# A change to a kernel

A Trainium2 kernel in Tile. Each change is traced through the code before it is run; then its result is given, and at the end why.

## The inputs

From the reference program:

~~~python
D_MODEL = 1024
BATCH = 1
SEQ = 1024
DEPTH = 1
LRU_WIDTH = D_MODEL
LRU_HEADS = 16
LRU_BLOCK = LRU_WIDTH // LRU_HEADS
CONV_WIDTH = 4
CONV_LEFT = 2
RGLRU_C = 8.0
N_DIR = 2
N_HEADS = 16
N_KV_HEADS = 4
HEAD_DIM = 64
GROUP = N_HEADS // N_KV_HEADS
WINDOW = 128
BLOCK = 128
D_FF = ((8 * D_MODEL // 3 + 255) // 256) * 256
N_BRANCH = 2
Q_W = N_HEADS * HEAD_DIM
KV_W = N_KV_HEADS * HEAD_DIM
IN_W = 2 * LRU_WIDTH + Q_W + 2 * KV_W + N_BRANCH * D_MODEL
EPS = 1e-6
NEG_INF = -1e30
kernel_name = "hybrid_rglru_swa_gated_encoder"
_drawn_inputs = setup_inputs
def setup_inputs(seed: int = 0) -> dict:
    key = jax.random.key(seed)
    ks = jax.random.split(key, 20)
    f32 = jnp.float32
    x = jax.random.normal(ks[0], (BATCH, SEQ, D_MODEL), f32)
    norm_mix_g = 1.0 + 0.05 * jax.random.normal(ks[1], (DEPTH, D_MODEL), f32)
    w_in = jax.random.normal(ks[2], (DEPTH, D_MODEL, IN_W), f32) * D_MODEL ** -0.5
    b_gate = 0.01 * jax.random.normal(ks[3], (DEPTH, N_BRANCH * D_MODEL), f32)
    conv_w = jax.random.normal(ks[4], (DEPTH, CONV_WIDTH, LRU_WIDTH), f32) * CONV_WIDTH ** -0.5
    conv_b = 0.01 * jax.random.normal(ks[5], (DEPTH, LRU_WIDTH), f32)
    u = jax.random.uniform(ks[6], (DEPTH, N_DIR, LRU_WIDTH), f32, minval=0.9, maxval=0.999)
    p = u ** (1.0 / RGLRU_C)
    lru_lambda = jnp.log(p) - jnp.log1p(-p)
    lru_wa = jax.random.normal(ks[7], (DEPTH, N_DIR, LRU_HEADS, LRU_BLOCK, LRU_BLOCK), f32) * LRU_BLOCK ** -0.5
    lru_ba = 0.01 * jax.random.normal(ks[8], (DEPTH, N_DIR, LRU_WIDTH), f32)
    lru_wx = jax.random.normal(ks[9], (DEPTH, N_DIR, LRU_HEADS, LRU_BLOCK, LRU_BLOCK), f32) * LRU_BLOCK ** -0.5
    lru_bx = 0.01 * jax.random.normal(ks[10], (DEPTH, N_DIR, LRU_WIDTH), f32)
    attn_sink = 0.5 * jax.random.normal(ks[11], (DEPTH, N_HEADS), f32)
    w_out = jax.random.normal(ks[12], (DEPTH, D_MODEL, D_MODEL), f32) * D_MODEL ** -0.5
    norm_ffn_g = 1.0 + 0.05 * jax.random.normal(ks[13], (DEPTH, D_MODEL), f32)
    w_ffn_in = jax.random.normal(ks[14], (DEPTH, D_MODEL, 2 * D_FF), f32) * D_MODEL ** -0.5
    w_ffn_out = jax.random.normal(ks[15], (DEPTH, D_FF, D_MODEL), f32) * D_FF ** -0.5
    norm_final_g = 1.0 + 0.05 * jax.random.normal(ks[16], (D_MODEL,), f32)
    return {"x": x, "norm_mix_g": norm_mix_g, "w_in": w_in, "b_gate": b_gate,
            "conv_w": conv_w, "conv_b": conv_b, "lru_lambda": lru_lambda,
            "lru_wa": lru_wa, "lru_ba": lru_ba, "lru_wx": lru_wx, "lru_bx": lru_bx,
            "attn_sink": attn_sink, "w_out": w_out, "norm_ffn_g": norm_ffn_g,
            "w_ffn_in": w_ffn_in, "w_ffn_out": w_ffn_out, "norm_final_g": norm_final_g}
def setup_inputs(seed=0):
    import zlib
    import numpy as np
    out = dict(_drawn_inputs(seed))
    spreads = {}
    factors = {'b_gate': 40.222, 'lru_ba': 64.0, 'lru_bx': 50.899, 'attn_sink': 5.651}
    for name, (base, spread) in spreads.items():
        noise = np.random.default_rng([zlib.crc32(name.encode()), seed]).standard_normal(out[name].shape)
        drawn = base * np.exp(spread * noise) if base else spread * noise
        out[name] = __import__('jax').numpy.asarray(drawn.astype(out[name].dtype))
    for name, factor in factors.items():
        out[name] = (out[name] * factor).astype(out[name].dtype)
    return out
~~~

## The kernel

This version passes the check below. Parts that the changes do not touch are left out, as marked.

~~~python
from contextlib import ExitStack
from heapq import heappop, heappush
from itertools import count
import concourse.bass as bass
import concourse.tile as tile
from concourse import mybir
from concourse._compat import with_exitstack
from concourse.masks import make_identity
F32 = mybir.dt.float32
F32R = mybir.dt.float32r
AF = mybir.ActivationFunctionType
ALU = mybir.AluOpType
PSUM = bass.MemoryType.PSUM
P = 128
S = 1024
D = 1024
KD = D // P
NT = S // P
H = 16
HKV = 4
HD = 64
DFF = 2816
NFF = DFF // P
EPS = 1e-6
C_RG = 8.0
@with_exitstack
def kernel_body(
    ctx: ExitStack,
    tc: tile.TileContext,
    x: bass.AP,
# ... lines 31 to 43 left out
    w_ffn_in: bass.AP,
    w_ffn_out: bass.AP,
    norm_final_g: bass.AP,
    out: bass.AP,
):
    nc = tc.nc
    act, dve, pool, pe = nc.scalar, nc.vector, nc.gpsimd, nc.tensor
    dma = nc.sync.dma_start
    ctx.enter_context(tc.manual_schedule(engines={mybir.EngineType.PE}))
    const = ctx.enter_context(tc.tile_pool(name="const", bufs=1))
    xp = ctx.enter_context(tc.tile_pool(name="xp", bufs=2 * KD))
    kmp = ctx.enter_context(tc.tile_pool(name="kmp", bufs=10))
    wp = ctx.enter_context(tc.tile_pool(name="wp", bufs=3))
    qup = ctx.enter_context(tc.tile_pool(name="qup", bufs=4))
    psA = ctx.enter_context(tc.tile_pool(name="psA", bufs=2, space=PSUM))
    def xtile(name, dt=F32R):
        return xp.tile([P, S], dt, name=name, tag="x")
    def kmtile(name, dt):
        return kmp.tile([P, S], dt, name=name, tag="km")
    def qutile(name, dt=F32):
        return qup.tile([P, S], dt, name=name, tag="qu")
    def ptile():
        return psA.tile([P, 512], F32, name="pa", tag="pa")
    clock = [0.0]
    waiting = []
    serial = count()
    def mm(o, lhsT, rhs, start, stop):
        pe.matmul(o, lhsT, rhs, start=start, stop=stop, skip_group_check=True)
        clock[0] += rhs.shape[-1] * 0.00042
    def tr(o, i):
        pe.transpose(o, i, ident)
        clock[0] += 0.11
    def spawn(gen, delay=0.0):
        heappush(waiting, (clock[0] + delay, next(serial), gen))
    def resume():
        at, _, gen = heappop(waiting)
        clock[0] = max(clock[0], at)
        try:
            spawn(gen, next(gen))
        except StopIteration:
            pass
    def run_due():
        while waiting and waiting[0][0] <= clock[0]:
            resume()
    def drain(flag):
        while not flag():
            resume()
    splits = {}
    prep = {"hi": "pool", "lo": "pool"}
    def to_hi(eng, o, i):
        if eng == "act":
            act.activation(o, i, AF.Copy)
        elif eng == "dve":
            dve.tensor_copy(o, i)
        else:
            pool.tensor_scalar(out=o, in0=i, scalar1=1.0, scalar2=1.0, op0=ALU.mult, op1=ALU.mult)
    def to_lo(eng, o, i, hi):
        (dve if eng == "dve" else pool).tensor_tensor(out=o, in0=i, in1=hi.bitcast(F32), op=ALU.subtract)
    def split_weight(key, src, view, hi_tile, lo_tile):
        raw = wp.tile([P, S], F32, name="wraw", tag="wraw", bufs=2)
        dma(raw.rearrange("p (k n) -> p k n", k=KD) if view == "col" else raw, src)
        to_hi(prep["hi"], hi_tile, raw)
        to_lo(prep["lo"], lo_tile, raw, hi_tile)
        splits[key] = (hi_tile, lo_tile)
    def ring(key, src, view):
        hi = wp.tile([P, S], F32R, name="whi", tag="whi")
        lo = wp.tile([P, S], F32R, name="wlo", tag="wlo")
        split_weight(key, src, view, hi, lo)
    def cols(w, o):
        return w[0, :, o:o + P].rearrange("(k p) n -> p k n", p=P)
# ... lines 114 to 119 left out
    for c in range(KD):
        if c + 1 < KD:
            stream.append((("q", c + 1), cols(w_in, 2048 + (c + 1) * P), "col"))
        stream.append((("zb", c), cols(w_in, 4608 + c * P), "col"))
    order = [("g", 0), ("za", 0), ("u", 0), ("g", 1), ("u", 1), ("za", 1)]
    for c in range(2, KD):
        order += [("u", c), ("g", c), ("za", c)]
    base = {"u": 0, "g": 1024, "za": 3584}
    for w, c in order:
        stream.append(((w, c), cols(w_in, base[w] + c * P), "col"))
    for h in range(2):
        for c in range(KD):
            stream.append((("wo", h, c), w_out[0, c * P:(c + 1) * P, :], "row"))
    stream_index = {k: i for i, (k, _, _) in enumerate(stream)}
    pos = [0]
    def fetch_weights(upto):
        while pos[0] < len(stream) and pos[0] <= upto:
            ring(*stream[pos[0]])
            pos[0] += 1
    def weight(key, ahead=2):
        fetch_weights(stream_index[key] + ahead)
        return splits[key]
    def half_product(key, n, xh, xl, o):
        hi, lo = weight(key)
        hi = hi.rearrange("p (k n) -> p k n", k=KD)
        lo = lo.rearrange("p (k n) -> p k n", k=KD)
        sl = slice(n * 512, (n + 1) * 512)
        for k in range(KD):
            mm(o, hi[:, k, :], xh[k][:, sl], k == 0, False)
            mm(o, hi[:, k, :], xl[k][:, sl], False, False)
            mm(o, lo[:, k, :], xh[k][:, sl], False, k == KD - 1)
            yield
    def project(key, xh, xl, evac):
        for n in range(2):
            ps = ptile()
            yield from half_product(key, n, xh, xl, ps)
            evac(n, slice(n * 512, (n + 1) * 512), ps)
    ident = const.tile([P, P], F32, name="ident")
    make_identity(nc, ident)
    eps_t = const.tile([P, 1], F32, name="eps_t")
    pool.memset(eps_t, EPS)
    pv = const.tile([P, P], F32, name="pv")
    NPAR = 120
    sink = const.tile([P, H], F32, name="sink")
    nsink = const.tile([P, H], F32, name="nsink")
    sp4 = const.tile([P, 16], F32, name="sp4")
    spm8 = const.tile([P, 16], F32, name="spm8")
    hbg = const.tile([P, KD], F32, name="hbg")
    lt = [const.tile([P, 16], F32, name=f"lt{i}") for i in range(4)]
    def g_mix(k):
        return pv[:, k:k + 1]
    def g_ffn(k):
        return pv[:, 8 + k:9 + k]
    def bg(c):
        return pv[:, 16 + c:17 + c]
    def cw(k, c):
        return pv[:, 32 + k * 8 + c:33 + k * 8 + c]
    def cb(c):
        return pv[:, 64 + c:65 + c]
    def gb(t, d, c):
        o = (88, 104)[t] + d * 8 + c
        return pv[:, o:o + 1]
    stat = const.tile([P, 4 * NT], F32, name="stat")
    rstd = const.tile([P, 3 * NT], F32, name="rstd")
    last_sqrt = [None]
    def rms_scale(src, junk, i):
        a = stat[:, i:i + 1]
        r = rstd[:, i:i + 1]
        act.activation(junk, src, AF.Square, accum_out=a)
        last_sqrt[0] = act.activation(r, a, AF.Sqrt, bias=eps_t, scale=1.0 / D).ins
        dve.reciprocal(r, r)
        return r
    def transpose_split(tiles, col, g, ps, xh, xl):
        for j, t in enumerate(tiles):
            tr(ps[:, j * P:(j + 1) * P], t[:, col * P:(col + 1) * P])
        act.activation(xh, ps, AF.Copy, scale=g)
        dve.scalar_tensor_tensor(out=xl, in0=ps, scalar=g, in1=xh.bitcast(F32),
                                 op0=ALU.mult, op1=ALU.subtract)
    def woven(prods, transposes):
        lead = 3
        for k in range(lead):
            transposes(k)
        for k, _ in enumerate(prods):
            if k + lead < KD:
                transposes(k + lead)
            yield
# ... lines 206 to 210 left out
        def f(n, sl, ps):
            for a in range(2):
                kv = 2 * j + a
                if n == 0:
                    Kh[kv] = kmtile(f"kh{kv}", F32R)
                    Kl[kv] = kmtile(f"kl{kv}", F32R)
                src = ps[a * HD:(a + 1) * HD, :]
                for b in range(2):
                    rows = slice(b * HD, (b + 1) * HD)
                    act.activation(Kh[kv][rows, sl], src, AF.Copy)
                    dve.tensor_tensor(out=Kl[kv][rows, sl], in0=src, in1=Kh[kv][rows, sl].bitcast(F32),
                                      op=ALU.subtract)
        return f
    def startup():
        with tc.tile_pool(name="p0", bufs=1) as p0, tc.tile_pool(name="ps0", bufs=1, space=PSUM) as ps0:
            act.activation(stat[:, 4 * NT - 1:4 * NT], eps_t, AF.Sqrt)
            prow = p0.tile([P, P], F32, name="prow", tag="prow")
# ... lines 228 to 238 left out
            for t in range(NT):
                a = p0.tile([P, D], F32, name="xt", tag="xt", bufs=NT)
# ... lines 241 to 247 left out
            pps = ps0.tile([P, 512], F32, name="pps", tag="pps")
            pe.transpose(pps[:, 0:NPAR], prow[0:NPAR, :], ident[0:NPAR, 0:NPAR])
            dve.tensor_copy(pv[:, 0:NPAR], pps[:, 0:NPAR])
            def norm(hf):
                for t in range(4 * hf, 4 * hf + 4):
                    junk = p0.tile([P, D], F32, name="junk", tag="junk", bufs=2)
                    r = rms_scale(xt[t], junk, t)
                    dve.tensor_scalar(out=xt[t], in0=xt[t], scalar1=r, scalar2=None, op0=ALU.mult)
            def transposes(hf):
                sl = slice(hf * 512, hf * 512 + 512)
                def f(k):
                    ps = ps0.tile([P, 512], F32, name="trp", tag="trp", bufs=4)
                    transpose_split(xt[4 * hf:4 * hf + 4], k, g_mix(k), ps, xh[k][:, sl], xl[k][:, sl])
                return f
# ... lines 262 to 271 left out
        e, z, z2, po = lt
        act.activation(e, lam, AF.Abs)
        act.activation(e, e, AF.Exp, scale=-1.0)
# ... lines 275 to 287 left out
    HEAD_TIME = 18.0
    Q = {}
    sB = {}
    att = {"done": 0, "scored": 0, "gated": 0}
    def attention_setup(st):
        p1 = st.enter_context(tc.tile_pool(name="p1", bufs=1))
        psB = st.enter_context(tc.tile_pool(name="ps1", bufs=1, space=PSUM))
        absd = p1.tile([P, 384], F32, name="absd")
        V = p1.tile([P, NT, HKV, 2 * HD], F32R, name="V")
# ... lines 297 to 308 left out
    def attention(p1, psB, absd, V):
        def small(tag):
            return p1.tile([P, 4], F32, name=tag, tag=tag, bufs=4)
        def half(tag, bufs, dt=F32):
            return p1.tile([P, 512], dt, name=tag, tag=tag, bufs=bufs)
        def bank(tag):
            return psB.tile([P, 512], F32, name=tag, tag=tag, bufs=2)
        def evac_v(j):
            def turn(n, vf):
                yield 2.0
                pt = bank("pt")
                for i in range(4):
                    tr(pt[:, i * P:(i + 1) * P], vf[:, i * P:(i + 1) * P])
                pv4 = pt.rearrange("p (b k d) -> p b k d", b=4, k=2)
                vh = V[:, n * 4:n * 4 + 4, 2 * j:2 * j + 2, 0:HD]
                vl = V[:, n * 4:n * 4 + 4, 2 * j:2 * j + 2, HD:2 * HD]
                for kk in range(2):
                    act.activation(vh[:, :, kk, :], pv4[:, :, kk, :], AF.Copy)
                    dve.tensor_tensor(out=vl[:, :, kk, :], in0=pv4[:, :, kk, :],
                                      in1=vh[:, :, kk, :].bitcast(F32), op=ALU.subtract)
            def f(n, sl, ps):
                vf = half("tmp", 2)
                act.activation(vf, ps, AF.Copy)
                spawn(turn(n, vf))
            return f
        def evac_q(c):
            def f(n, sl, ps):
                for a in range(2):
                    if n == 0:
                        drain(lambda: att["scored"] >= 2 * (c - 1))
                        Q[c, a] = qutile("q", F32R)
                    q = Q[c, a]
                    src = ps[a * HD:(a + 1) * HD, :]
                    act.activation(q[0:HD, sl], src, AF.Copy, scale=HD ** -0.5)
                    dve.scalar_tensor_tensor(out=q[HD:P, sl], in0=src, scalar=HD ** -0.5,
                                             in1=q[0:HD, sl].bitcast(F32), op0=ALU.mult, op1=ALU.subtract)
                if n == 1:
                    if c == 0:
                        spawn(heads(), 3.0)
                    Q[c] = clock[0] + 3.0
            return f
        def evac_zb(c):
            def f(n, sl, ps):
                drain(lambda: att["gated"] >= 2 * c + n - 2)
                s = half("sB", 3)
                act.activation(s, ps, AF.Tanh, bias=hbg[:, c:c + 1], scale=0.5)
                sB[c, n] = s
            return f
        def heads():
            start = clock[0]
            for h in range(H):
# ... lines 360 to 362 left out
                bias = p1.tile([P, 384], F32, name="bias", tag="bias", bufs=2)
# ... lines 364 to 369 left out
        def scores(h, bias, prob):
# ... lines 371 to 373 left out
            for hf in range(2):
                mx, nm, sm, es = small("mx"), small("nm"), small("sm"), small("es")
                part = []
                for j in range(4):
# ... lines 378 to 384 left out
                    s = p1.tile([P, 384], F32, name="s", tag="s", bufs=10)
# ... lines 386 to 405 left out
        def values(h, prob):
# ... lines 407 to 411 left out
            def product(kb, ph, pl, q0, n):
                if kb in (3, 4):
                    parts = ((0, 256, 0, 256), (1, 0, 256, 256))
                else:
                    parts = ((q0 // 4, (q0 % 4) * P, 0, n),)
                for i, m in enumerate((ph, pl)):
                    for b, dst, so, w in parts:
                        first = i == 0 and (kb == 0 or (kb == 3 and b == 1))
                        if first:
                            yp[b] = bank("yp")
                        mm(yp[b][:, dst:dst + w], V[:, kb, kv, :], m[:, so:so + w], first,
                           i == 1 and ((kb == 4 and b == 0) or kb == 7))
                if kb in (4, 7):
                    finish(0 if kb == 4 else 1)
            def finish(b):
                if a == 0 and b == 0:
                    mB.append(kmtile(f"y{c}", F32))
                y = mB[c][:, b * 512:(b + 1) * 512]
                tmp = half("tmp", 2)
                act.activation(tmp[rows, :], yp[b][other, :], AF.Copy)
                dve.tensor_tensor(out=y[rows, :], in0=yp[b][rows, :], in1=tmp[rows, :], op=ALU.add)
                if a == 1:
                    att[c, b] = True
                    spawn(gate(c, b))
# ... lines 436 to 463 left out
        def gate(c, b):
            while (c, b) not in sB:
                yield 0.5
            y = mB[c][:, b * 512:(b + 1) * 512]
            dve.scalar_tensor_tensor(out=y, in0=sB.pop((c, b)), scalar=1.0, in1=y, op0=ALU.add, op1=ALU.mult)
            att["gated"] += 1
# ... lines 470 to 472 left out
    def evac_u(c):
        ps = gs.pop(("u", c))
        uc = qutile("uc")
        act.activation(uc, ps, AF.Identity, bias=cb(c), scale=cw(2, c))
        for k in (0, 1, 3):
            sh = k - 2
            lo, hi = max(0, -sh), min(S, S - sh)
            dve.scalar_tensor_tensor(out=uc[:, lo:hi], in0=ps[:, lo + sh:hi + sh], scalar=cw(k, c),
                                     in1=uc[:, lo:hi], op0=ALU.mult, op1=ALU.add)
        gs["uc", c] = uc
    def evac_g(c):
        def f(n, sl, ps):
            if n == 0:
                gs["g", c] = qutile("gg")
            act.activation(gs["g", c][:, sl], ps, AF.Gelu_apprx_tanh)
        return f
    def evac_za(c):
        def f(n, sl, ps):
            if n == 0:
                gs["za", c] = qutile("sA")
            act.activation(gs["za", c][:, sl], ps, AF.Sigmoid, bias=bg(c))
            if n == 1:
                g = gs["g", c]
                pool.tensor_tensor(out=g, in0=g, in1=gs.pop(("za", c)), op=ALU.mult)
                gs["ga", c] = g
        return f
    def lru_chunk(p2, psB, graw, c):
        def t2(tag, bufs=1, dt=F32):
            return p2.tile([P, S], dt, name=tag, tag=tag, bufs=bufs)
# ... lines 502 to 505 left out
        gh = p2.tile([P, 4, P], F32R, name="gh", tag="gh", bufs=2)
        gl = p2.tile([P, 4, P], F32R, name="gl", tag="gl", bufs=2)
# ... lines 508 to 515 left out
        for d in range(2):
            for t in range(2):
                gp = psB.tile([P, S], F32, name="gp", tag="gp", bufs=2)
# ... lines 519 to 542 left out
        for d in range(2):
# ... lines 544 to 551 left out
            hs.append(r)
        dve.tensor_tensor(out=hs[0], in0=hs[0], in1=hs[1], op=ALU.add)
        while ("ga", c) not in gs:
            yield 0.5
        g = gs.pop(("ga", c))
        dve.tensor_tensor(out=g, in0=g, in1=hs[0], op=ALU.mult)
        dve.scalar_tensor_tensor(out=mB[c], in0=mB[c], scalar=0.5, in1=g, op0=ALU.mult, op1=ALU.add)
        lru["done"] += 1
    st1 = ExitStack()
    st2 = ExitStack()
    st2ps = ExitStack()
    def mixers():
        yield from startup()
# ... lines 565 to 570 left out
        for c in range(KD):
            if c + 1 < KD:
                yield from project(("q", c + 1), xh, xl, evac_q(c + 1))
            yield from project(("zb", c), xh, xl, evac_zb(c))
        env = [None]
        def switch():
            if env[0] is None and att["done"] == H and att["gated"] == 2 * KD:
                st1.close()
                p2 = st2.enter_context(tc.tile_pool(name="p2", bufs=1))
                psB = st2ps.enter_context(tc.tile_pool(name="ps2", bufs=1, space=PSUM))
                graw = p2.tile([P, 4, P], F32, name="graw")
                pool.memset(graw, 0.0)
                env[0] = (p2, psB, graw)
        def u_halves(c):
            ps = env[0][1].tile([P, S], F32, name="pu", tag="pu", bufs=1)
            for n in range(2):
                yield from half_product(("u", c), n, xh, xl, ps[:, n * 512:(n + 1) * 512])
            gs["u", c] = ps
            evac_u(c)
            spawn(lru_chunk(*env[0], c))
        for _ in project(("g", 0), xh, xl, evac_g(0)):
            switch()
            yield
        for _ in project(("za", 0), xh, xl, evac_za(0)):
            switch()
            yield
        drain(lambda: att["done"] == H and att["gated"] == 2 * KD)
        switch()
        yield from u_halves(0)
# ... lines 600 to 606 left out
    for _ in mixers():
        run_due()
    prep["hi"], prep["lo"] = "act", "pool"
    drain(lambda: lru["gates"] == KD)
    st2ps.close()
    psB3 = ctx.enter_context(tc.tile_pool(name="ps3", bufs=6, space=PSUM))
    parts = {}
    def bank6():
        return psB3.tile([P, 512], F32, name="wo", tag="wo")
    def merged_split(hf, c):
        m = xtile("mm")
        src = mB[c][:, hf * 512:(hf + 1) * 512]
        act.activation(m[:, 0:512], src, AF.Copy)
        dve.tensor_tensor(out=m[:, 512:1024], in0=src, in1=m[:, 0:512].bitcast(F32), op=ALU.subtract)
        parts[hf, c] = m
    def out_half(hf):
        po = {}
        for c in range(KD):
            if c + 2 < KD and (hf, c + 2) not in parts:
                merged_split(hf, c + 2)
            whi, wlo = weight(("wo", hf, c))
            m = parts.pop((hf, c))
            for j in range(4):
                mh, ml = m[:, j * P:(j + 1) * P], m[:, 512 + j * P:512 + (j + 1) * P]
                for n in range(2):
                    if c == 0:
                        po[j, n] = ptile() if j == 3 else bank6()
                    o = slice(n * 512, (n + 1) * 512)
                    mm(po[j, n], mh, whi[:, o], c == 0, False)
                    mm(po[j, n], ml, whi[:, o], False, False)
                    mm(po[j, n], mh, wlo[:, o], False, c == KD - 1)
                    yield
        return po
    def run(gen):
        while True:
            try:
                next(gen)
            except StopIteration as e:
                return e.value
            run_due()
    x1 = []
    xr = {}
    env2 = {}
    def load_residual(hf):
        for t in range(hf * 4, hf * 4 + 4):
            xr[t] = env2["p3"].tile([P, D], F32, name="xr", tag="xr")
            dma(xr[t], x[0, t * P:(t + 1) * P, :])
    def residual(hf, po):
        for j in range(4):
            t = hf * 4 + j
            for n in range(2):
                o = slice(n * 512, (n + 1) * 512)
                dve.tensor_tensor(out=x1[t][:, o], in0=xr[t][:, o], in1=po[j, n], op=ALU.add)
    def open_residual():
        st2.close()
        p23 = ctx.enter_context(tc.tile_pool(name="p23", bufs=1))
        x1.extend(p23.tile([P, D], F32, name=f"x1_{t}") for t in range(NT))
        env2["s0"] = lambda: p23.tile([P, 512], F32, name="s0", tag="s0")
        env2["stack"] = ExitStack()
        env2["p3"] = env2["stack"].enter_context(tc.tile_pool(name="p3", bufs=4))
        env2["g"] = env2["p3"].tile([P, D], F32, name="gffn", tag="gffn", bufs=1)
        dma(env2["g"], norm_ffn_g[0:1, :].to_broadcast([P, D]))
        load_residual(0)
    def first_half():
        gen = out_half(0)
        while True:
            try:
                next(gen)
            except StopIteration as e:
                return e.value
            if lru["done"] == KD and not x1:
                open_residual()
            yield
    weight(("wo", 0, 0))
    for c in range(4):
        merged_split(0, c)
    lru["mm"] = True
    po = run(first_half())
    def norm2(hf):
        for j in range(4):
            t = hf * 4 + j
            a = qutile("xg") if hf == 0 else xr[t]
            r = rms_scale(x1[t], a, NT + t)
            dve.scalar_tensor_tensor(out=a, in0=x1[t], scalar=r, in1=env2["g"], op0=ALU.mult, op1=ALU.mult)
            xg.append(a)
    xg = []
    residual(0, po)
    for c in range(2):
        merged_split(1, c)
    load_residual(1)
    norm2(0)
    po = run(out_half(1))
    with tc.high_priority():
        residual(1, po)
    lo4, hi4 = slice(0, 512), slice(512, 1024)
    X = {}
    t1 = [None, None]
    def t1_part(j):
        return t1[j // 2][:, (j % 2) * 512:(j % 2) * 512 + 512]
    def operand_x(name, new):
        src = {
            "B11": lambda j: xg[j][:, lo4], "B21": lambda j: xg[j][:, hi4],
            "T3": lambda j: xg[4 + j][:, lo4], "B22": lambda j: xg[4 + j][:, hi4],
            "T1": t1_part, "T2": lambda j: xg[j][:, lo4], "T4": lambda j: xg[j][:, hi4],
        }[name]
        X[name] = []
        for k in range(4):
            ps = bank6()
            for j in range(4):
                tr(ps[:, j * P:(j + 1) * P], src(j)[:, k * P:(k + 1) * P])
            t = new(k)
            with tc.high_priority():
                act.activation(t[:, lo4], ps, AF.Copy)
                dve.tensor_tensor(out=t[:, hi4], in0=ps, in1=t[:, lo4].bitcast(F32), op=ALU.subtract)
            X[name].append(t)
            yield
    WITH = {"A11": "B11", "A12": "B21", "S4": "B22", "A22": "T4", "S1": "T1", "S2": "T2", "S3": "T3"}
    raws = {}
    sums = {}
    opnd = {}
    env4 = {}
    NPRE = 4
    seq = [(c, o) for c in range(NPRE) for o in ("A11", "A12")]
    seq += [(c, o) for c in range(NPRE) for o in ("S1", "S2", "S3", "A22", "S4")]
    seq += [(c, o) for c in range(NPRE, NFF) for o in ("A11", "S1", "S2", "A12", "S3", "A22", "S4")]
    seq_index = {k: i for i, k in enumerate(seq)}
    made = [0]
    def load_pair(c, part):
        if c >= NFF or (c, part) in raws:
            return
        if part == 0:
            t = wp.tile([P, S], F32, name="wraw", tag="wraw", bufs=2)
        elif c == 0:
            t = wp.tile([P, S], F32, name="wup0", tag="wlo")
        else:
            t = qutile("wup")
        dma(t.rearrange("p (k n) -> p k n", k=KD), cols(w_ffn_in, part * DFF + c * P))
        raws[c, part] = t
    def make_operand(c, o):
        if c < NPRE and o in ("A11", "A12"):
            load_pair(c, 0)
            g = raws[c, 0]
            if o == "A12":
                del raws[c, 0]
        else:
            for part in range(2):
                load_pair(c, part)
                if o not in ("A11", "S1", "S2"):
                    load_pair(c + 1, part)
            g = raws[c, 0]
        if o in ("A11", "A12"):
            src = g[:, lo4] if o == "A11" else g[:, hi4]
        else:
            u = raws[c, 1]
            if o == "A22":
                src = u[:, hi4]
            elif o == "S1":
                src = sums[c] = env2["s0"]() if c == 0 else env4["half"]("s", 2)
                pool.tensor_tensor(out=src, in0=u[:, lo4], in1=u[:, hi4], op=ALU.add)
            elif o == "S2":
                src = sums[c]
                pool.tensor_tensor(out=src, in0=src, in1=g[:, lo4], op=ALU.subtract)
            elif o == "S3":
                src = u[:, lo4]
                pool.tensor_tensor(out=src, in0=g[:, lo4], in1=src, op=ALU.subtract)
            else:
                src = sums[c]
                pool.tensor_tensor(out=src, in0=g[:, hi4], in1=src, op=ALU.subtract)
        t = wp.tile([P, S], F32R, name="wop", tag=("whi", "wlo")[made[0] % 2])
        act.activation(t[:, lo4], src, AF.Copy)
        to_lo("pool" if c < 1 else "dve", t[:, hi4], src, t[:, lo4])
        opnd[c, o] = t
    def need_operand(c, o, ahead):
        while made[0] < len(seq) and made[0] <= seq_index[c, o] + ahead:
            make_operand(*seq[made[0]])
            made[0] += 1
    def product(c, o, bank, first, last, ahead=4):
        need_operand(c, o, ahead)
        w = opnd.pop((c, o))
        for k in range(4):
            wh, wl = w[:, k * P:(k + 1) * P], w[:, 512 + k * P:512 + (k + 1) * P]
            xk = X[WITH[o]][k]
            mm(bank, wh, xk[:, lo4], first and k == 0, False)
            mm(bank, wh, xk[:, hi4], False, False)
            mm(bank, wl, xk[:, lo4], False, last and k == 3)
            yield
    dram = ctx.enter_context(tc.tile_pool(name="hid", bufs=1, space=bass.MemoryType.DRAM))
    hid = {}
    def block(c, pre=None):
        a, p1 = pre if pre else (None, None)
        if not pre:
            H = qutile("H")
            a = ptile()
            p1 = H[:, lo4]
            yield from product(c, "A11", a, True, True)
            with tc.high_priority():
                act.activation(p1, a, AF.Copy)
        d = bank6()
        yield from product(c, "S1", d, True, True, 1 if c == 0 else 4)
        b = bank6()
        yield from product(c, "S2", b, True, True)
        u2 = env4["half"]("u2")
        with tc.high_priority():
            dve.tensor_tensor(out=u2, in0=b, in1=p1, op=ALU.add)
        if not pre:
            yield from product(c, "A12", a, False, True)
        else:
            H = qutile("H")
        sg0 = env4["half"]("sg0")
        act.activation(sg0, a, AF.Silu)
        yield from product(c, "S3", b, False, True)
        u3 = env4["half"]("u3")
        with tc.high_priority():
            dve.tensor_tensor(out=u3, in0=b, in1=p1, op=ALU.add)
            dve.tensor_tensor(out=H[:, hi4], in0=u3, in1=d, op=ALU.add)
        if c == NFF - 1:
            fetch_out(1)
        e = bank6()
        yield from product(c, "A22", e, True, True)
        dve.tensor_tensor(out=H[:, lo4], in0=u3, in1=e, op=ALU.subtract)
        (dve if c < NPRE else pool).tensor_tensor(out=H[:, lo4], in0=H[:, lo4], in1=sg0, op=ALU.mult)
        yield from product(c, "S4", d, False, True)
        sg1 = env4["half"]("sg1")
        dve.tensor_tensor(out=sg1, in0=u2, in1=d, op=ALU.add)
        act.activation(sg1, sg1, AF.Silu)
        (dve if c < NPRE else pool).tensor_tensor(out=H[:, hi4], in0=H[:, hi4], in1=sg1, op=ALU.mult)
        hid[c] = dram.tile([P, S], F32, name=f"hid{c}")
        dma(hid[c], H)
    def weave(gen, parts):
        for _ in gen:
            next(parts, None)
            yield
    def swiglu():
        pre = []
        first = operand_x("B11", lambda k: xtile("x2"))
        for _ in range(3):
            next(first)
        p1p = [wp.tile([P, S], F32, name="p1p", tag="whi") for _ in range(NPRE // 2)]
        need_operand(1, "A12", 0)
        norm2(1)
        for j in range(4):
            if j % 2 == 0:
                t1[j // 2] = kmtile("t1", F32)
            pool.tensor_tensor(out=t1_part(j), in0=xg[4 + j][:, lo4], in1=xg[j][:, lo4], op=ALU.subtract)
        def fed():
            yield from first
            yield from operand_x("B21", lambda k: xtile("x2"))
            for j in range(4):
                new, old = xg[4 + j], xg[j]
                dve.tensor_tensor(out=old[:, lo4], in0=new[:, hi4], in1=t1_part(j), op=ALU.subtract)
                pool.tensor_tensor(out=new[:, lo4], in0=new[:, hi4], in1=new[:, lo4], op=ALU.subtract)
                dve.tensor_tensor(out=old[:, hi4], in0=old[:, lo4], in1=old[:, hi4], op=ALU.subtract)
        def later():
            yield from operand_x("T1", lambda k: xtile("x2"))
            yield from operand_x("T2", lambda k: kmtile("x2", F32R))
            yield from operand_x("T3", lambda k: kmtile("x2", F32R))
            yield from operand_x("B22", lambda k: xtile("x2"))
            env2["stack"].close()
            p4 = env4["stack"].enter_context(tc.tile_pool(name="p4", bufs=1))
            env4["half"] = lambda tag, bufs=1: p4.tile([P, 512], F32, name=tag, tag=tag, bufs=bufs)
            env4["x2"] = lambda: p4.tile([P, S], F32R, name="x2", tag="x2", bufs=2)
        parts = fed()
        for c in range(NPRE):
            a = ptile() if c < 2 else bank6()
            p1 = p1p[c // 2][:, (c % 2) * 512:(c % 2) * 512 + 512]
            yield from weave(product(c, "A11", a, True, True, 2), parts)
            with tc.high_priority():
                act.activation(p1, a, AF.Copy)
            yield from weave(product(c, "A12", a, False, True, 2 if c < NPRE - 1 else 0), parts)
            pre.append((a, p1))
            if c == 0:
                for _ in parts:
                    pass
            if c == 1:
                parts = later()
            if c == NPRE - 2:
                load_pair(0, 1)
        need_operand(0, "S2", 0)
        for _ in parts:
            pass
        parts = operand_x("T4", lambda k: kmtile("x2", F32R) if k < 2 else env4["x2"]())
        yield from weave(block(0, pre[0]), parts)
        for c in range(1, NFF):
            yield from block(c, pre[c] if c < NPRE else None)
    NSTREAM = 9
    TAIL = 4
    passes = [(0, c) for c in range(NFF)]
    passes += [(1, c) for c in list(range(NSTREAM)) + list(range(NSTREAM, NFF))]
    fo_w = {}
    fo_h = {}
    ready = [0]
    def fetch_out(i):
        while ready[0] < len(passes) and ready[0] <= i:
            hf, c = passes[ready[0]]
            ready[0] += 1
            raw = env4["half"]("s", 2)
            dma(raw, hid[c][:, hf * 512:(hf + 1) * 512])
            if c < NSTREAM or hf == 0:
                if c < NSTREAM:
                    hi = wp.tile([P, S], F32R, name="whi", tag="whi")
                    lo = wp.tile([P, S], F32R, name="wlo", tag="wlo")
                else:
                    n = c - NSTREAM
                    new = (lambda: xtile("wk")) if n < 8 else (lambda: kmtile("wk", F32R))
                    hi, lo = new(), new()
                split_weight(("fo", c), w_ffn_out[0, c * P:(c + 1) * P, :], "row", hi, lo)
                fo_w[c] = splits.pop(("fo", c))
            t = qutile("h", F32R)
            act.activation(t[:, lo4], raw, AF.Copy)
            dve.tensor_tensor(out=t[:, hi4], in0=raw, in1=t[:, lo4].bitcast(F32), op=ALU.subtract)
            fo_h[hf, c] = t
    env4["stack"] = ExitStack()
    ctx.enter_context(env4["stack"])
    prep["hi"], prep["lo"] = "act", "dve"
    run(swiglu())
    gfin = env4["x2"]().bitcast(F32)
    dma(gfin, norm_final_g.rearrange("(o d) -> o d", o=1).to_broadcast([P, D]))
    def fo_step(po, hf, c, j, first, last):
        whi, wlo = fo_w[c]
        h = fo_h[hf, c]
        hh, hl = h[:, j * P:(j + 1) * P], h[:, 512 + j * P:512 + (j + 1) * P]
        for n in range(2):
            o = slice(n * 512, (n + 1) * 512)
            mm(po[n], hh, whi[:, o], first, False)
            mm(po[n], hl, whi[:, o], False, False)
            mm(po[n], hh, wlo[:, o], False, last)
    def fo_evac(po, t):
        a = [stat[:, 2 * NT + t:2 * NT + t + 1], stat[:, 3 * NT + t:3 * NT + t + 1]]
        for n in range(2):
            o = slice(n * 512, (n + 1) * 512)
            with tc.high_priority():
                dve.tensor_tensor(out=x1[t][:, o], in0=x1[t][:, o], in1=po[n], op=ALU.add)
            junk = env4["half"](("sg0", "sg1")[n])
            act.activation(junk, x1[t][:, o], AF.Square, accum_out=a[n])
        r = rstd[:, 2 * NT + t:2 * NT + t + 1]
        dve.tensor_tensor(out=r, in0=a[0], in1=a[1], op=ALU.add)
        act.activation(r, r, AF.Sqrt, bias=eps_t, scale=1.0 / D)
        dve.reciprocal(r, r)
        for n in range(2):
            o = slice(n * 512, (n + 1) * 512)
            dve.scalar_tensor_tensor(out=x1[t][:, o], in0=x1[t][:, o], scalar=r, in1=gfin[:, o],
                                     op0=ALU.mult, op1=ALU.mult)
            dma(out[0, t * P:(t + 1) * P, o], x1[t][:, o])
    i = 0
    for hf in range(2):
        order = [c for h, c in passes if h == hf]
        body = order if hf == 0 else order[:-TAIL]
        po = {}
        for c in body:
            fetch_out(i + 2)
            i += 1
            for j in range(4):
                if c == body[0]:
                    po[j] = [ptile() if j == 0 else bank6() for _ in range(2)]
                fo_step(po[j], hf, c, j, c == body[0], hf == 0 and c == body[-1])
        if hf == 1:
            fetch_out(len(passes))
            for j in range(4):
                for c in order[-TAIL:]:
                    fo_step(po[j], hf, c, j, False, c == order[-1])
                fo_evac(po[j], 4 + j)
        else:
            for j in range(4):
                fo_evac(po[j], j)
_INS = ['x', 'norm_mix_g', 'w_in', 'b_gate', 'conv_w', 'conv_b', 'lru_lambda', 'lru_wa', 'lru_ba', 'lru_wx',
        'lru_bx', 'attn_sink', 'w_out', 'norm_ffn_g', 'w_ffn_in', 'w_ffn_out', 'norm_final_g']
_OUTS = [((1, 1024, 1024), 'float32')]
def kernel(**inputs):
    import numpy as _np
    import concourse.bacc as _bacc
    import concourse.tile as _tile
    from concourse import mybir as _mybir
    from concourse.bass_utils import run_bass_kernel_spmd as _run
    nc = _bacc.Bacc("TRN2", target_bir_lowering=False, num_devices=1)
    arrays, args = {}, []
    for name in _INS:
        a = _np.ascontiguousarray(inputs[name])
        arrays[f"in_{name}_dram"] = a
        args.append(nc.dram_tensor(f"in_{name}_dram", a.shape, _mybir.dt.from_np(a.dtype), kind="ExternalInput").ap())
    for i, (shape, dtype) in enumerate(_OUTS):
        dt = _mybir.dt.from_np(_np.dtype(dtype))
        args.append(nc.dram_tensor(f"out_{i}_dram", shape, dt, kind="ExternalOutput").ap())
    with _tile.TileContext(nc) as tc:
        kernel_body(tc, *args)
    r = _run(nc, [arrays], core_ids=[0])
    return r.results[0]["out_0_dram"]
~~~

## The check

Each version is built for the chip and then run in the instruction-level simulator with its race detector on. The run must end, and the outputs must be finite and agree with the reference within bounds. A version can fail by a data race, a semaphore race, a deadlock, NaN or inf, wrong values, a read of memory that it has not written, or a refusal by the build. The simulator fills memory that was never written with NaN and refuses most reads of bytes that still belong to an earlier tile. Tile gives a tile its slot at its first write; tiles of one tag take their slots in the order in which the code first writes them, while other ready work may be reordered; a deadlock over slots is found when the kernel is built. The race detector takes semaphore waits and drains, with what follows from them, as order. Queue order serves between TensorE's matmuls and transposes, except in the row-tile case below; on another engine it does not order a compute instruction's write after an earlier compute instruction's read, whatever the distance. It also counts as data races, when nothing orders them, two engines on one PSUM bank and 32-partition quadrant, reads included; two matmuls from different row tiles of one tiling mode into one bank and quadrant; and two Pool instructions in which different Q7 cores both read or both write the same 16 partitions, the cores being counted from each operand's start partition. A wait on an engine's compute instruction covers its earlier compute instructions. Most reads of SBUF or PSUM bytes last written under another tensor's name are refused, padding included.

## Change 1, to the kernel above

~~~diff
--- before.py
+++ after.py
@@ -1,6 +1,6 @@
 from contextlib import ExitStack
 from heapq import heappop, heappush
-from itertools import count
+from itertools import chain, count
 import concourse.bass as bass
 import concourse.tile as tile
 from concourse import mybir
@@ -725,6 +725,7 @@
     sums = {}
     opnd = {}
     env4 = {}
+    last_sum = [None]
     NPRE = 4
     seq = [(c, o) for c in range(NPRE) for o in ("A11", "A12")]
     seq += [(c, o) for c in range(NPRE) for o in ("S1", "S2", "S3", "A22", "S4")]
@@ -771,14 +772,15 @@
                 pool.tensor_tensor(out=src, in0=g[:, lo4], in1=src, op=ALU.subtract)
             else:
                 src = sums[c]
-                pool.tensor_tensor(out=src, in0=g[:, hi4], in1=src, op=ALU.subtract)
-        t = wp.tile([P, S], F32R, name="wop", tag=("whi", "wlo")[made[0] % 2])
+                last_sum[0] = pool.tensor_tensor(out=src, in0=g[:, hi4], in1=src, op=ALU.subtract).ins
+        t = wp.tile([P, S], F32R, name="wop", tag=("whi", "wlo", "whi", "wlo", "wlo")[made[0] % 5])
         act.activation(t[:, lo4], src, AF.Copy)
         to_lo("pool" if c < 1 else "dve", t[:, hi4], src, t[:, lo4])
         opnd[c, o] = t
     def need_operand(c, o, ahead):
         while made[0] < len(seq) and made[0] <= seq_index[c, o] + ahead:
-            make_operand(*seq[made[0]])
+            with tc.high_priority():
+                make_operand(*seq[made[0]])
             made[0] += 1
     def product(c, o, bank, first, last, ahead=4):
         need_operand(c, o, ahead)
@@ -820,16 +822,22 @@
             dve.tensor_tensor(out=u3, in0=b, in1=p1, op=ALU.add)
             dve.tensor_tensor(out=H[:, hi4], in0=u3, in1=d, op=ALU.add)
         if c == NFF - 1:
-            fetch_out(1)
+            make_step(1)
         e = bank6()
         yield from product(c, "A22", e, True, True)
+        if c >= NPRE:
+            with tc.issue_after(last_sum[0]):
+                next(t2_parts)
         dve.tensor_tensor(out=H[:, lo4], in0=u3, in1=e, op=ALU.subtract)
         (dve if c < NPRE else pool).tensor_tensor(out=H[:, lo4], in0=H[:, lo4], in1=sg0, op=ALU.mult)
         yield from product(c, "S4", d, False, True)
         sg1 = env4["half"]("sg1")
         dve.tensor_tensor(out=sg1, in0=u2, in1=d, op=ALU.add)
         act.activation(sg1, sg1, AF.Silu)
-        (dve if c < NPRE else pool).tensor_tensor(out=H[:, hi4], in0=H[:, hi4], in1=sg1, op=ALU.mult)
+        i = (dve if c < NPRE else pool).tensor_tensor(out=H[:, hi4], in0=H[:, hi4], in1=sg1, op=ALU.mult)
+        if c >= NPRE:
+            with tc.issue_after(i.ins):
+                next(t2_parts)
         hid[c] = dram.tile([P, S], F32, name=f"hid{c}")
         dma(hid[c], H)
     def weave(gen, parts):
@@ -888,86 +896,145 @@
         yield from weave(block(0, pre[0]), parts)
         for c in range(1, NFF):
             yield from block(c, pre[c] if c < NPRE else None)
-    NSTREAM = 9
-    TAIL = 4
-    passes = [(0, c) for c in range(NFF)]
-    passes += [(1, c) for c in list(range(NSTREAM)) + list(range(NSTREAM, NFF))]
-    fo_w = {}
-    fo_h = {}
-    ready = [0]
-    def fetch_out(i):
-        while ready[0] < len(passes) and ready[0] <= i:
-            hf, c = passes[ready[0]]
-            ready[0] += 1
-            raw = env4["half"]("s", 2)
-            dma(raw, hid[c][:, hf * 512:(hf + 1) * 512])
-            if c < NSTREAM or hf == 0:
-                if c < NSTREAM:
-                    hi = wp.tile([P, S], F32R, name="whi", tag="whi")
-                    lo = wp.tile([P, S], F32R, name="wlo", tag="wlo")
-                else:
-                    n = c - NSTREAM
-                    new = (lambda: xtile("wk")) if n < 8 else (lambda: kmtile("wk", F32R))
-                    hi, lo = new(), new()
-                split_weight(("fo", c), w_ffn_out[0, c * P:(c + 1) * P, :], "row", hi, lo)
-                fo_w[c] = splits.pop(("fo", c))
-            t = qutile("h", F32R)
-            act.activation(t[:, lo4], raw, AF.Copy)
-            dve.tensor_tensor(out=t[:, hi4], in0=raw, in1=t[:, lo4].bitcast(F32), op=ALU.subtract)
-            fo_h[hf, c] = t
+    NH = NFF // 2
+    T2 = [None] * NH
+    def make_t2(m):
+        T2[m] = dram.tile([P, 512], F32, name=f"t2_{m}")
+        for q in (0, 256):
+            s0 = env2["s0"]()
+            a, b = s0[:, 0:256], s0[:, 256:512]
+            dma(a, wo_block("B22", m)[:, q:q + 256])
+            dma(b, wo_block("B12", m)[:, q:q + 256])
+            yield
+            pool.tensor_tensor(out=a, in0=a, in1=b, op=ALU.subtract)
+            dma(b, wo_block("B11", m)[:, q:q + 256])
+            yield
+            pool.tensor_tensor(out=a, in0=a, in1=b, op=ALU.add)
+            dma(T2[m][:, q:q + 256], a)
+    t2_parts = chain.from_iterable(make_t2(m) for m in range(NH))
+    def wo_block(name, m):
+        if name == "T2":
+            return T2[m]
+        r = (m + (NH if name[1] == "2" else 0)) * P
+        return w_ffn_out[0, r:r + P, hi4 if name[2] == "2" else lo4]
+    hres = {}
+    def load_h(c, half):
+        if c not in hres:
+            hres[c] = xtile("h", F32) if c < 16 else kmtile("h", F32)
+        dma(hres[c][:, half], hid[c][:, half])
+    SEVEN = (("A11", "B11"), ("A12", "B21"), ("S2", "T2"), ("A22", "T4"), ("S1", "T1"), ("S3", "T3"), ("S4", "B22"))
+    LOADS = {"T1": ("B12", "B11"), "T3": ("B22", "B12"), "T4": ("T2", "B21")}
+    steps = [(p, m) for p in range(7) for m in range(NH)]
+    made2 = [0]
+    opnd2 = {}
+    def make_step(i):
+        while made2[0] < len(steps) and made2[0] <= i:
+            p, m = steps[made2[0]]
+            made2[0] += 1
+            an, bn = SEVEN[p]
+            raw, raw2 = (lambda t: (t[:, lo4], t[:, hi4]))(qutile("wq"))
+            for t, n in zip((raw, raw2), LOADS.get(bn, (bn,))):
+                dma(t, wo_block(n, m))
+            if bn in LOADS:
+                pool.tensor_tensor(out=raw, in0=raw, in1=raw2, op=ALU.subtract)
+            if an == "A11":
+                load_h(m, lo4)
+                src = hres[m][:, lo4]
+            elif an == "A12":
+                load_h(m + NH, lo4)
+                load_h(m, hi4)
+                src = hres[m + NH][:, lo4]
+            elif an == "S2":
+                load_h(m + NH, hi4)
+                src = hres[m][:, lo4]
+                a21, a22 = hres[m][:, hi4], hres[m + NH][:, hi4]
+                pool.tensor_tensor(out=a22, in0=a21, in1=a22, op=ALU.add)
+                dve.tensor_tensor(out=a21, in0=src, in1=a21, op=ALU.subtract)
+                pool.tensor_tensor(out=src, in0=a22, in1=src, op=ALU.subtract)
+            elif an == "A22":
+                src = kmtile("a22", F32)[:, lo4]
+                dma(src, hid[m + NH][:, hi4])
+            elif an == "S1":
+                src = hres[m + NH][:, hi4]
+            elif an == "S3":
+                src = hres[m][:, hi4]
+            else:
+                src = hres[m + NH][:, lo4]
+                pool.tensor_tensor(out=src, in0=src, in1=hres[m][:, lo4], op=ALU.subtract)
+            ho = wp.tile([P, S], F32R, name="ho", tag="whi")
+            wo = wp.tile([P, S], F32R, name="wo", tag="wlo")
+            with tc.high_priority():
+                for o, i_ in ((wo, raw), (ho, src)):
+                    act.activation(o[:, lo4], i_, AF.Copy)
+                    dve.tensor_tensor(out=o[:, hi4], in0=i_, in1=o[:, lo4].bitcast(F32), op=ALU.subtract)
+            opnd2[p, m] = (ho, wo)
     env4["stack"] = ExitStack()
     ctx.enter_context(env4["stack"])
     prep["hi"], prep["lo"] = "act", "dve"
     run(swiglu())
     gfin = env4["x2"]().bitcast(F32)
     dma(gfin, norm_final_g.rearrange("(o d) -> o d", o=1).to_broadcast([P, D]))
-    def fo_step(po, hf, c, j, first, last):
-        whi, wlo = fo_w[c]
-        h = fo_h[hf, c]
-        hh, hl = h[:, j * P:(j + 1) * P], h[:, 512 + j * P:512 + (j + 1) * P]
-        for n in range(2):
-            o = slice(n * 512, (n + 1) * 512)
-            mm(po[n], hh, whi[:, o], first, False)
-            mm(po[n], hl, whi[:, o], False, False)
-            mm(po[n], hh, wlo[:, o], False, last)
-    def fo_evac(po, t):
-        a = [stat[:, 2 * NT + t:2 * NT + t + 1], stat[:, 3 * NT + t:3 * NT + t + 1]]
-        for n in range(2):
-            o = slice(n * 512, (n + 1) * 512)
-            with tc.high_priority():
-                dve.tensor_tensor(out=x1[t][:, o], in0=x1[t][:, o], in1=po[n], op=ALU.add)
-            junk = env4["half"](("sg0", "sg1")[n])
-            act.activation(junk, x1[t][:, o], AF.Square, accum_out=a[n])
+    TAIL = 4
+    def ssq(t, n):
+        return stat[:, (2 + n) * NT + t:(2 + n) * NT + t + 1]
+    def add_to(t, half, bank, op=ALU.add):
+        dve.tensor_tensor(out=x1[t][:, half], in0=x1[t][:, half], in1=bank, op=op)
+    def square(t, n):
+        junk = env4["half"](("sg0", "sg1")[n])
+        act.activation(junk, x1[t][:, (lo4, hi4)[n]], AF.Square, accum_out=ssq(t, n))
+        if n == 0:
+            pool.tensor_tensor(out=x1[t][:, lo4], in0=x1[t][:, lo4], in1=gfin[:, lo4], op=ALU.mult)
+    def finish(t):
         r = rstd[:, 2 * NT + t:2 * NT + t + 1]
-        dve.tensor_tensor(out=r, in0=a[0], in1=a[1], op=ALU.add)
+        dve.tensor_tensor(out=r, in0=ssq(t, 0), in1=ssq(t, 1), op=ALU.add)
         act.activation(r, r, AF.Sqrt, bias=eps_t, scale=1.0 / D)
         dve.reciprocal(r, r)
-        for n in range(2):
-            o = slice(n * 512, (n + 1) * 512)
-            dve.scalar_tensor_tensor(out=x1[t][:, o], in0=x1[t][:, o], scalar=r, in1=gfin[:, o],
-                                     op0=ALU.mult, op1=ALU.mult)
-            dma(out[0, t * P:(t + 1) * P, o], x1[t][:, o])
-    i = 0
-    for hf in range(2):
-        order = [c for h, c in passes if h == hf]
-        body = order if hf == 0 else order[:-TAIL]
-        po = {}
-        for c in body:
-            fetch_out(i + 2)
-            i += 1
-            for j in range(4):
-                if c == body[0]:
-                    po[j] = [ptile() if j == 0 else bank6() for _ in range(2)]
-                fo_step(po[j], hf, c, j, c == body[0], hf == 0 and c == body[-1])
-        if hf == 1:
-            fetch_out(len(passes))
-            for j in range(4):
-                for c in order[-TAIL:]:
-                    fo_step(po[j], hf, c, j, False, c == order[-1])
-                fo_evac(po[j], 4 + j)
+        dve.scalar_tensor_tensor(out=x1[t][:, hi4], in0=x1[t][:, hi4], scalar=r, in1=gfin[:, hi4],
+                                 op0=ALU.mult, op1=ALU.mult)
+        dma(out[0, t * P:(t + 1) * P, hi4], x1[t][:, hi4])
+        act.activation(x1[t][:, lo4], x1[t][:, lo4], AF.Copy, scale=r)
+        dma(out[0, t * P:(t + 1) * P, lo4], x1[t][:, lo4])
+    def evac(p, j, bank):
+        if p in (0, 1):
+            add_to(j, lo4, bank)
+            if p == 1:
+                square(j, 0)
+        elif p == 2:
+            add_to(j, hi4, bank)
+        elif p == 3:
+            add_to(4 + j, lo4, bank, ALU.subtract)
+        elif p == 4:
+            add_to(4 + j, hi4, bank)
+        elif p == 5:
+            for n, o in enumerate((lo4, hi4)):
+                add_to(4 + j, o, bank)
+                square(4 + j, n)
+            finish(4 + j)
         else:
-            for j in range(4):
-                fo_evac(po[j], j)
+            add_to(j, hi4, bank)
+            square(j, 1)
+            finish(j)
+    bx, by = {}, {}
+    for p in range(7):
+        banks = by if p in (1, 3, 4, 6) else bx
+        fresh = p in (0, 1, 3, 4)
+        last = p == 6
+        tail = TAIL if last else 1
+        body = [(m, j) for m in range(NH - tail) for j in range(4)]
+        body += [(m, j) for j in range(4) for m in range(NH - tail, NH)]
+        for m, j in body:
+            make_step(p * NH + m + 2)
+            if p == 0 and j == 3:
+                next(t2_parts, None)
+            if fresh and m == 0:
+                banks[j] = ptile() if p == 0 and j < 2 else bank6()
+            ho, wo = opnd2[p, m]
+            hh, hl = ho[:, j * P:(j + 1) * P], ho[:, 512 + j * P:512 + (j + 1) * P]
+            mm(banks[j], hh, wo[:, lo4], fresh and m == 0, False)
+            mm(banks[j], hl, wo[:, lo4], False, False)
+            mm(banks[j], hh, wo[:, hi4], False, m == NH - 1)
+            if m == NH - 1:
+                evac(p, j, banks[j])
 _INS = ['x', 'norm_mix_g', 'w_in', 'b_gate', 'conv_w', 'conv_b', 'lru_lambda', 'lru_wa', 'lru_ba', 'lru_wx',
         'lru_bx', 'attn_sink', 'w_out', 'norm_ffn_g', 'w_ffn_in', 'w_ffn_out', 'norm_final_g']
 _OUTS = [((1, 1024, 1024), 'float32')]
~~~

### Trace

1. The diff, hunk by hunk.
 - Imports: `chain` is added.
 - `last_sum` is a new one-entry list.
 - `make_operand`: the last subtraction's `.ins` is stored. The `wop` tag now follows a cycle of five over `whi` and `wlo`.
 - `need_operand`: `make_operand` now runs inside `tc.high_priority()`.
 - `block`: `fetch_out(1)` becomes `make_step(1)`. Two `next(t2_parts)` calls are added for `c >= NPRE`, each inside `tc.issue_after`.
 - Output projection: the resident-weight passes are replaced by seven products over 11 row blocks. They use new DRAM tiles `t2_m`, `hres` in tags `x` and `km`, `wq` in tag `qu`, `a22` in tag `km`, `ho` in tag `whi` and `wo` in tag `wlo`. PSUM goes into `bx` and `by`. `evac`, `square` and `finish` are new.

2. Tag cycle of `wop`, first trips. `seq` indices 0 to 9 now get whi, wlo, whi, wlo, wlo, whi, wlo, whi, wlo, wlo. Both tags have three slots (`wp`, `bufs=3`), and the two `p1p` tiles also take `whi`. Does a tile ever wait for a later one?
 - `whi` first writes, in order: 0, 2, `p1p[0]`, 5, `p1p[1]`, 7. Operand 5 needs 0 released, `p1p[1]` needs 2, and 7 needs 5, which is the (2, A12) product and precedes it on TensorE.
 - `wlo` first writes, in order: 1, 3, 4, 6, `wup0`, 8, 9, 11. Each needs a slot of an operand whose product is earlier.
 - Block 0: 12 takes `whi` after 10, whose S3 product precedes S4.
 - A middle trip with look-ahead 4 holds five consecutive operands, which is two `whi` and three `wlo`. That fits 3 and 3.
 Products run in `seq` order, so every wait points backwards. This closes.

3. `high_priority` and `issue_after`. Do the new edges form a loop? `last_sum[0]` is the S4 subtraction, traced before A22's product returns, because look-ahead 4 from S2 already reaches S4. `i.ins` is a Pool instruction there, since `c >= NPRE`. Both targets are traced before the dependants, and nothing in `block` reads what `make_t2` makes. No loop.

4. `make_t2` count. Each `m` yields four times, so 11 blocks yield 44 times and the 45th `next` runs the last tail. Blocks 4 to 21 make 36 calls, so the bare `next` never raises. Pass 0 adds one at `j == 3` for each of 11 values of `m`, giving 47. All T2 writes are therefore traced in pass 0. The first T2 read is traced at step 22, during pass 1. The value is B22 - B12 + B11, as wanted. `s0` has one slot, and each use in `make_t2` ends with the DMA into `T2[m]`, so the next allocation after it waits only for that.

5. Algebra. P1 goes to `bx`, and P6 (`S2`,`T2`) then accumulates there, giving U2. P7 (`S3`,`T3`) accumulates again, giving U3. `by` holds P2, then P4, then P5, and P3 (`S4`,`B22`) is added onto P5.
 - Top left: P1 + P2, from passes 0 and 1.
 - Top right: U2 from pass 2 and P5 + P3 from pass 6.
 - Bottom left: -P4 + U3.
 - Bottom right: P5 + U3.
 All four match. The in-place sums in step `S2` give `a22 = A21 + A22`, `a21 = A11 - A21` and `src = S1 - A11`, in an order that reads each old value before it is overwritten. `S4` reads `hres[m][:, lo4]`, by then S2. Right.

6. First writes of `hres`. Are all halves loaded before use? Pass 0 loads `m` lo, pass 1 loads `m + 11` lo and `m` hi, pass 2 loads `m + 11` hi. Pass 3 takes A22 afresh from `hid`, needed because pass 2 overwrote it. There are 22 tiles: 16 in `x`, which has 2 * 8 slots, and 6 in `km`. `a22` rotates through the other 4 of 10. At `make_step(1)` the A11, S1, S2 and A12 products of block 21 are traced, so the slots of B11, B21 and T1 can come free. Closed.

7. PSUM. Two `ptile` banks and two `bank6` banks hold `bx`, and four `bank6` banks hold `by`. Six `bank6` slots suffice. Passes 3 and 4 take four fresh ones after the previous `by` is evacuated by `add_to`. Only the first matmul of a fresh bank has `start`, so passes 2, 5 and 6 add, in keeping with the Trainium skill on PSUM: without `first_mm` a set bit means accumulate.

8. Normalisation. `square` with `n == 0` sums the squares and then multiplies the low half by `gfin`. `finish` scales it by `r`, and the high half by `r` and `gfin`. `x1[j]` low is complete after pass 1. The Pool multiply has SBUF operands only. Legal.

9. Slots for `ho` and `wo` in passes 0 to 5. There `tail` is 1. The body takes `m` in order with all four `j` inside, and look-ahead 2 keeps at most three steps live. `whi` and `wlo` each have three slots, so this fits exactly: `ho` of `m + 2` waits for `m - 1`, already consumed.

10. Pass 6. Here `tail = TAIL if last else 1` gives 4, with `TAIL = 4`. The body is `m` = 0..6 with four `j`, and then `[(m, j) for j in range(4) for m in range(NH - tail, NH)]`: (7,0), (8,0), (9,0), (10,0), (7,1), ... up to (10,3). How many `ho` tiles are live at once?
 - At (7,0), `make_step(66 + 9)` makes `m` = 9. At (8,0), `make_step(76)` makes `m` = 10.
 - `ho` of 7 is read again at (7,1), (7,2) and (7,3). Those of 8 and 9 are likewise read until `j = 3`.
 - At (10,0) the matmul needs `ho` of 10, so four `ho` and four `wo` tiles are needed together.
 `ho = wp.tile([P, S], F32R, name="ho", tag="whi")` gives no `bufs`, so the pool's 3 apply. The same holds for `wo` in `wlo`.

11. Can anything break that wait? The first write of `ho` for 10 needs the release of 7, 8 or 9. The earliest release is after (7,3). TensorE is under `tc.manual_schedule(engines={mybir.EngineType.PE})`, so (10,0) precedes (7,1). The matmul at (10,0) waits for the operand, the operand for the slot, and the slot for matmuls behind (10,0). No other slot of these tags is left, and no copy elsewhere is used: `opnd2[p, m]` is the only source. In the removed code a tail of 4 was held by four `qu` slots for `h`, and weights of the last blocks sat in `x` and `km` tiles. The new operands sit in the three-slot tags, so the constant no longer fits.

12. Weighing. The algebra, DRAM tiles, banks and `wop` cycle close. The cycle in steps 10 and 11 follows from counts alone and holds on any order of the other engines. The forecast is a deadlock over `whi` and `wlo` in the last pass, found when the kernel is built.

Verdict before the run: it deadlocks (chance of passing: 4 in 100).

### Result

The version deadlocked.

~~~text
DeadlockException: Deadlock detected!
Tile wo_12179 (needed by I-12180, InstActivation from kernel.py::968) is waiting for a slot of tag 'wlo' of pool 'wp' (bufs=3); all of that tag's slots are held by wo_12125, wo_12146, wo_12167.
Tile ho_12178 (needed by I-12182, InstActivation from kernel.py::968) is waiting for a slot of tag 'whi' of pool 'wp' (bufs=3); all of that tag's slots are held by ho_12124, ho_12145, ho_12166.
If the tiles on a line above must be live at the same time, raise bufs= for their tag or give some of them another tag.
  line 1056, in kernel: with _tile.TileContext(nc) as tc:
~~~

## Trying a fix

Steps 10 and 11 found it: wo_12179 and ho_12178 belong to block 10 of pass 6, and the three holders named for each tag are blocks 7, 8 and 9. The tail must span no more blocks than the three slots of whi and wlo, so TAIL becomes 3.

~~~diff
--- before.py
+++ after.py
@@ -975,5 +975,5 @@
     gfin = env4["x2"]().bitcast(F32)
     dma(gfin, norm_final_g.rearrange("(o d) -> o d", o=1).to_broadcast([P, D]))
-    TAIL = 4
+    TAIL = 3
     def ssq(t, n):
         return stat[:, (2 + n) * NT + t:(2 + n) * NT + t + 1]
~~~

With three tail blocks, all four j of block 7 come before (8,0). Block 10's ho and wo then take block 7's slots, whose readers precede on TensorE, and blocks 8, 9 and 10 fill three slots exactly. No SBUF is added and the sums keep their terms. The build had already given slots to the operands up to block 9, so what remains as a risk is a fault hidden by the deadlock, such as a race or wrong value; the algebra speaks against wrong values. Chance of passing: 88 in 100.

The patched version passed the check.

The run confirms that three tail blocks fit the three slots of `whi` and `wlo`, and the check found no second fault behind the deadlock; the patched version was not run on a chip. The patch cures the fault for the check and adds no order beyond the shorter tail. It gives up one tail block, so 9 instead of 12 matmuls stand between the last evacuations. A fourth slot for both tags could keep `TAIL` at 4, if SBUF allows; no run tested that.

## Why change 1 failed

A slot comes free only after the last use of its tile, and a wait for it may not stand ahead of that use on a queue of fixed order. The limit comes from `bufs=3` on `wp`. Before the change the tail of 4 was safe because its four `h` tiles had the four slots of `qu`, and the weights were resident, made in the first half.

On a chip. The build stops while the instructions are being ordered, so no program exists and nothing reaches a chip.

The trace in hindsight. The forecast was right, and steps 10 and 11 decided it. One false statement, in step 4: "All T2 writes are therefore traced in pass 0". The second DMA into `T2[m]` is traced at call 4m + 5, and blocks 4 to 21 make 36 calls, so `T2[0]` to `T2[7]` are complete before pass 0 and only `T2[8]` to `T2[10]` finish in it. The step's conclusion stands, since the first read is traced at step 22. Step 11 is loose on the removed code: with `n = c - NSTREAM`, the weights of its tail blocks 18 to 21 (`n` from 9 to 12) all sat in `km` tiles, none in `x`. The deadlock alone left the algebra, DRAM order and banks untested; the patched version passed with those lines unchanged, which bears out steps 5 and 7.

To carry over. When a change moves operands into other tags while keeping a tail that sweeps several blocks for each output tile, count the blocks read before the first is released and compare that with `bufs` of the new tag. Count the last pass apart from the others, since only it has the longer tail here.
